# A change to a kernel

A Trainium2 kernel in Tile for eight cores. Each change is traced through the code before it is run; then its result is given, and at the end why.

## The inputs

From the reference program:

~~~python
D_MODEL = 1024
BATCH = 1
SEQ = 256
DEPTH = 2
N_MEM = 256
BLOCK_Q = 128
EPS = 1e-6
ROPE_THETA = 10000.0
DA_HEADS = 4
DA_DIM = 64
DA_QK = DA_HEADS * 2 * DA_DIM
DA_V = DA_HEADS * 2 * DA_DIM
SB_HEADS = 4
SB_DIM = 128
SB_W = SB_HEADS * SB_DIM
GD_HEADS = 4
GD_DIM = 128
GD_W = GD_HEADS * GD_DIM
GD_CONV = 4
GD_CHUNK = 64
N_BRANCH = 3
IN_SPLITS = (DA_QK, DA_QK, DA_V, SB_W, SB_W, SB_W, GD_W, GD_W, GD_W, GD_W, GD_HEADS, GD_HEADS, N_BRANCH * D_MODEL)
D_IN = 2 * DA_QK + DA_V + 3 * SB_W + 4 * GD_W + 2 * GD_HEADS + N_BRANCH * D_MODEL
X_HEADS = 4
X_DIM = 128
X_W = X_HEADS * X_DIM
D_FF_DENSE = 2816
N_EXPERTS = 8
TOP_K = 2
D_FF_EXPERT = 3584
N_DENSE_LAYERS = (DEPTH + 1) // 2
N_MOE_LAYERS = DEPTH // 2
kernel_name = 'hybrid_diff_stickbreak_deltanet_moe'
~~~

The reference program's inputs, by name, type and shape, before any split over the cores:

~~~text
x: bfloat16 [1, 256, 1024]
mem: bfloat16 [1, 256, 1024]
norm_mix: bfloat16 [2, 1024]
w_in: bfloat16 [2, 1024, 8200]
gd_conv: bfloat16 [2, 4, 1536]
lam_q1: bfloat16 [2, 64]
lam_k1: bfloat16 [2, 64]
lam_q2: bfloat16 [2, 64]
lam_k2: bfloat16 [2, 64]
da_subln: bfloat16 [2, 128]
gd_a_log: bfloat16 [2, 4]
gd_dt_bias: bfloat16 [2, 4]
gd_norm: bfloat16 [2, 128]
w_br_a: bfloat16 [2, 512, 1024]
w_br_b: bfloat16 [2, 512, 1024]
w_br_c: bfloat16 [2, 512, 1024]
w_out: bfloat16 [2, 1024, 1024]
norm_x: bfloat16 [2, 1024]
norm_mem: bfloat16 [2, 1024]
w_q_x: bfloat16 [2, 1024, 512]
w_kv_x: bfloat16 [2, 1024, 1024]
w_o_x: bfloat16 [2, 512, 1024]
norm_ffn: bfloat16 [2, 1024]
w_gate_dense: bfloat16 [1, 1024, 2816]
w_up_dense: bfloat16 [1, 1024, 2816]
w_down_dense: bfloat16 [1, 2816, 1024]
w_router: bfloat16 [1, 1024, 8]
w_gate_exp: bfloat16 [1, 8, 1024, 3584]
w_up_exp: bfloat16 [1, 8, 1024, 3584]
w_down_exp: bfloat16 [1, 8, 3584, 1024]
norm_final: bfloat16 [1024]
~~~

## The kernel

This version passes the check below. Parts that the changes do not touch are left out, as marked.

~~~python
import math
import numpy as np
import ml_dtypes
import concourse.bass as bass
import concourse.tile as tile
from concourse import mybir
BF = mybir.dt.bfloat16
F16 = mybir.dt.float16
F32 = mybir.dt.float32
I32 = mybir.dt.int32
A = mybir.AluOpType
AF = mybir.ActivationFunctionType
AX = mybir.AxisListType
ALL = ("core_a", "core_b", "hbm")
GRP = [list(range(8))]
EPS = 1e-6
NEG = -1.0e30
RS128 = 128.0 ** -0.5
def input_shard_spec():
    return {
        "w_br_a": (None, None, ALL),
        "w_br_b": (None, None, ALL),
# ... lines 23 to 36 left out
def _tables():
# ... lines 38 to 46 left out
        same = (i[:, None] // (2 * s)) == (i[None, :] // (2 * s))
# ... lines 48 to 63 left out
    C = np.zeros((128, 256), np.float32)
    S = np.zeros((128, 256), np.float32)
    for p in range(128):
        C[p] = c[:, p % 32]
# ... lines 68 to 70 left out
    t["iota"] = np.tile(np.arange(256, dtype=np.float32)[None], (128, 1))
    t["eye8"] = np.eye(8, dtype=np.float32)
    return t
def kernel(tc, ins, outs):
# ... lines 75 to 82 left out
    def table(name, dt):
        key = (name, dt)
        if key not in tb:
            arr = tabs[name]
            if dt == BF:
                arr = arr.astype(ml_dtypes.bfloat16)
            elif dt == F16:
                arr = arr.astype(np.float16)
            tb[key] = nc.inline_tensor(np.ascontiguousarray(arr), name=f"tab_{name}_{dt.name if hasattr(dt, 'name') else dt}".replace(".", "_"))
        return tb[key]
    from contextlib import ExitStack
    es = ExitStack()
    with es:
        reg = es.enter_context(tc.sbuf_pool(name="reg", bufs=1))
        pp = es.enter_context(tc.psum_pool(name="ps", bufs=4))
        flip = [0]
        def PS(shape, dt=F32, tag=None):
            if tag is None:
                flip[0] ^= 1
                tag = "go"[flip[0]]
            return pp.tile(shape, dt, tag="ps" + tag, name="ps" + tag)
        def PG(shape, dt=F32):
            return PS(shape, dt, "g")
        def PO(shape, dt=F32):
            return PS(shape, dt, "o")
        KB = 1024
        SLOT = 24 * KB
        BYTES = {BF: 2, F16: 2, F32: 4, I32: 4}
        def R(shape, dt, name, off):
            return reg.tile(shape, dt, name=name, offset=off)
        class Area:
            def __init__(self, base, limit):
                self.base, self.cur, self.limit, self.memo = base, base, limit, {}
            def __call__(self, shape, dt, name, tag=None):
                tag = tag or name
# ... lines 118 to 120 left out
                n = (n + 31) // 32 * 32
                if tag not in self.memo:
                    self.memo[tag] = (self.cur, n)
                    self.cur += n
                    assert self.cur <= self.limit, (name, self.cur, self.limit)
                off, size = self.memo[tag]
                assert n <= size, (name, n, size)
                return R(shape, dt, name, off)
        LOW = 7 * SLOT
        TOP = LOW + 39 * KB + 768
        CT = Area(LOW, LOW + 11 * KB)
        MA = Area(LOW + 11 * KB, TOP)
        MIX = Area(5 * SLOT, 7 * SLOT)
        FFA = Area(5 * SLOT, 7 * SLOT)
        agC = MA([128, 8, 296], BF, "agC0", "agC")
        MB = Area(LOW + 11 * KB + 4736, TOP)
        AG = {"agA", "agB", "agC", "agD"}
        class _W:
            cur = MIX
        area = _W()
        def W(shape, dt, name, tag=None):
            if tag in AG and area.cur is not MB or tag == "agC":
                return MA(shape, dt, name, tag)
            return area.cur(shape, dt, name, tag)
        mm = nc.tensor.matmul
        act = nc.scalar.activation
        V = nc.vector
        G = nc.gpsimd
        nc.scalar.preload_act_table_set("natural_log_exp_and_others")
        def after(ins, prev):
            tc.add_manual_dep(ins.ins, prev.ins.name, mybir.DependencyInfo(mybir.DependencyClass.Sync, mybir.DependencyReason.DATA), reason="pace")
        pace = []
        def bulk(out, in_, depth=3):
            d = nc.sync.dma_start(out=out, in_=in_)
            if len(pace) >= depth:
                after(d, pace[-depth])
            pace.append(d)
# ... lines 158 to 160 left out
        U = CT([128, 128], F32, "U")
        lneg = MA([128, 128], F32, "lneg")
        lvl = MA([128, 7, 128], F16, "lvl")
        msb = MA([128, 2, 128], BF, "msb")
        mda = MA([128, 256], BF, "mda")
        rope = MA([128, 512], F32, "rope")
        iota = CT([128, 256], F32, "iota")
        onesb = CT([128, 128], BF, "onesb")
        onesf = CT([128, 256], F32, "onesf")
        onehot = CT([128, 8], F32, "onehot")
        epsc = CT([128, 1], F32, "epsc")
        onec = CT([128, 1], F32, "onec")
        cb = MA([128, 4, 128], BF, "cb")
        rows = R([8, 128], BF, "rows", 4 * SLOT + 12 * KB + 0)
        rowb = R([25, 128], BF, "rowb", 4 * SLOT + 12 * KB + 256)
        rowc = R([24, 128], BF, "rowc", 4 * SLOT + 12 * KB + 512)
        gt = CT([128, 33], F32, "gt")
        gtc = CT([128, 24], F32, "gtc")
        lamv = MIX([128, 4, 2, 64], BF, "lamv")
        lamp = MIX([128, 2, 2, 64], F32, "lamp")
        lams = MIX([128, 2, 2], F32, "lams")
        neglam = MA([128, 2], F32, "neglam")
        subg = MA([128, 2], F32, "subg")
        alog = MA([128, 2, 2], BF, "alog")
        nexpA = MA([128, 2], F32, "nexpA")
        sgn = MA([128, 2, 2], F32, "sgn")
        dtv = MA([128, 2, 2, 2], F32, "dtv")
        gfin = CT([128, 1024], BF, "gfin")
        wr = CT([128, 8], BF, "wr")
        wrf = CT([128, 8], F32, "wrf")
        diag = MA([128, 12, 128], F16, "diag")
        xin = R([128, 2, 1024], BF, "xin", 3 * SLOT)
        memin = R([128, 2, 1024], BF, "memin", 3 * SLOT + 4 * KB)
        memg = [R([128, 8, 256], F16, "memg%d" % l, 3 * SLOT + 8 * KB + l * 4 * KB) for l in range(2)]
        xg0 = R([128, 8, 256], F16, "xg0", 3 * SLOT + 16 * KB)
        xown = R([128, 2, 128], BF, "xown", 3 * SLOT + 20 * KB)
        S = nc.sync
        S.dma_start(out=rows[0:8, :], in_=ins["norm_mix"][0].rearrange("(a p) -> a p", p=128))
        for b in range(2):
            S.dma_start(out=xin[:, b, :], in_=ins["x"][0, b * 128:(b + 1) * 128, :])
        S.dma_start(out=cb[:], in_=table("cb", BF)[:, :].rearrange("p (a q) -> p a q", a=4))
        for s3 in (1, 0, 2):
            S.dma_start(out=rowc[s3 * 4:s3 * 4 + 4, :], in_=ins["gd_conv"][0, :, bass.ds(s3 * 512 + g * 128, 128)])
        for l in range(2):
            G.dma_start(out=alog[:, 0, l:l + 1], in_=ins["gd_a_log"][l:l + 1, bass.ds(g, 1)].to_broadcast([128, 1]))
            G.dma_start(out=alog[:, 1, l:l + 1], in_=ins["gd_dt_bias"][l:l + 1, bass.ds(g, 1)].to_broadcast([128, 1]))
        G.dma_start(out=rowb[0:16, :], in_=ins["norm_mem"][:, :].rearrange("l (a p) -> (l a) p", p=128))
        G.dma_start(out=rowb[16:18, :], in_=ins["da_subln"][:, :])
        G.dma_start(out=rowb[18:20, :], in_=ins["gd_norm"][:, :])
        G.dma_start(out=rowb[20:21, :], in_=ins["norm_mix"][1:2, bass.ds(pid * 128, 128)])
        G.dma_start(out=rowb[21:23, :], in_=ins["norm_x"][:, :])
        G.dma_start(out=rowb[23:25, :], in_=ins["norm_ffn"][:, :])
# ... lines 213 to 220 left out
        def load_layer_win(l, base):
            d = {}
            DM = (lambda out, in_: bulk(out, in_, 2)) if l else (lambda out, in_: nc.sync.dma_start(out=out, in_=in_))
            wgd = R([128, 4, 8, 128], BF, f"wgd{l}", base)
            wab = R([128, 8, 8], BF, f"wab{l}", base + 8 * KB)
            wv = R([128, 8, 2, 128], BF, f"wv{l}", base + 8 * KB + 128)
            wsb = R([128, 2, 8, 128], BF, f"wsb{l}", base + 12 * KB + 128)
            wda = R([128, 2, 8, 128], BF, f"wda{l}", base + 16 * KB + 128)
            wga = R([128, 3, 8, 128], BF, f"wga{l}", base + 20 * KB + 128)
            wdsw = R([128, 2, 8, 128], BF, f"wdsw{l}", base + 26 * KB + 128)
            def ld(dst, off):
                DM(out=dst, in_=win[l, :, bass.ds(off, 128)].rearrange("(k p) n -> p k n", p=128))
            for i, o in enumerate((3584, 3072)):
                ld(wgd[:, i], o + g * 128)
            if l == 0:
                nc.sync.dma_start(out=lvl[:], in_=table("lvl", F16)[:, :, :])
            DM(out=wab[:], in_=win[l, :, 5120:5128].rearrange("(k p) n -> p k n", p=128))
            ld(wgd[:, 2], 4096 + g * 128)
            ld(wsb[:, 0], 1536 + g * 128)
            ld(wsb[:, 1], 2048 + g * 128)
            if l == 0:
                nc.sync.dma_start(out=msb[:], in_=table("msb", BF)[hs, :].rearrange("p (b q) -> p b q", b=2))
            ld(wv[:, :, 0, :], 2560 + g * 128)
            ld(wv[:, :, 1, :], 1024 + g * 128)
            if l == 0:
                nc.sync.dma_start(out=rope[:], in_=table("rope", F32)[:, :])
                nc.sync.dma_start(out=mda[:], in_=table("mda", BF)[hs, :])
                for i, nme in enumerate(("lam_q1", "lam_k1", "lam_q2", "lam_k2")):
                    nc.sync.dma_start(out=lamv[:, i], in_=ins[nme][:, :].rearrange("l d -> (l d)").unsqueeze(0).to_broadcast([128, 128]).rearrange("p (l d) -> p l d", l=2))
            ld(wda[:, 0], 0 + g * 128)
            ld(wda[:, 1], 512 + g * 128)
            ld(wgd[:, 3], 4608 + g * 128)
            d.update(wgd=wgd, wab=wab, wv=wv, wsb=wsb, wda=wda, wga=wga, wdsw=wdsw, ldg=lambda: [ld(wga[:, i], 5128 + i * 1024 + pid * 128) for i in range(3)])
            return d
        def load_layer_small(l, base):
            d = {}
            DM = (lambda out, in_: bulk(out, in_, 2)) if l else (lambda out, in_: nc.sync.dma_start(out=out, in_=in_))
            wbr = R([128, 3, 4, 128], BF, f"wbr{l}", base)
            wo = R([128, 8, 128], BF, f"wo{l}", base + 3 * KB)
            wq = R([128, 8, 128], BF, f"wq{l}", base + 5 * KB)
            wox = R([128, 4, 128], BF, f"wox{l}", base + 7 * KB)
            for i, nme in enumerate(("w_br_a", "w_br_b", "w_br_c")):
                DM(out=wbr[:, i], in_=ins[nme][l].rearrange("(k p) n -> p k n", p=128))
            DM(out=wo[:], in_=ins["w_out"][l].rearrange("(k p) n -> p k n", p=128))
            DM(out=wq[:], in_=ins["w_q_x"][l].rearrange("(k p) n -> p k n", p=128))
            DM(out=wox[:], in_=ins["w_o_x"][l].rearrange("(k p) n -> p k n", p=128))
            d.update(wbr=wbr, wo=wo, wq=wq, wox=wox)
            return d
        def load_wkv(l):
            wkv = R([128, 2, 8, 128], BF, f"wkv{l}", 4 * SLOT + 4 * KB + l * 4 * KB)
            for i in range(2):
                nc.sync.dma_start(out=wkv[:, i], in_=ins["w_kv_x"][l, :, bass.ds(i * 512 + g * 128, 128)].rearrange("(k p) n -> p k n", p=128))
            return wkv
        lw[0] = load_layer_win(0, 0)
        V.memset(onesb[:], 1.0)
# ... lines 276 to 281 left out
        lw[0]["ldg"]()
        lw[0].update(load_layer_small(0, 32 * KB))
        S.dma_start(out=xown[:], in_=ins["x"][0, :, bass.ds(pid * 128, 128)].rearrange("(b p) d -> p b d", p=128))
        nc.sync.dma_start(out=memin[:], in_=ins["mem"][0].rearrange("(b p) d -> p b d", p=128))
        wkvs = [load_wkv(0), load_wkv(1)]
        FC = [(0, 128), (128, 128), (256, 96)]
        wfg = R([128, 8, 352], BF, "wfg", 2 * SLOT)
        wfu = R([128, 8, 352], BF, "wfu", 2 * SLOT + 5632)
        wfd = R([128, 3, 1024], BF, "wfd", 2 * SLOT + 11264)
        nc.sync.dma_start(out=wfg[:], in_=ins["w_gate_dense"][0].rearrange("(k p) n -> p k n", p=128))
        nc.sync.dma_start(out=wfu[:], in_=ins["w_up_dense"][0].rearrange("(k p) n -> p k n", p=128))
        for i, (o, n) in enumerate(FC):
            nc.sync.dma_start(out=wfd[0:n, i, :], in_=ins["w_down_dense"][0, o:o + n, :])
        S.dma_start(out=onehot[:], in_=table("eye8", F32)[bass.ds(pid, 1), :].to_broadcast([128, 8]))
        S.dma_start(out=iota[:], in_=table("iota", F32)[:, :])
        S.dma_start(out=gfin[:], in_=ins["norm_final"][:].unsqueeze(0).to_broadcast([128, 1024]))
        S.dma_start(out=wr[:], in_=ins["w_router"][0])
        for l in (1,):
            for s3 in range(3):
                S.dma_start(out=rowc[l * 12 + s3 * 4:l * 12 + s3 * 4 + 4, :], in_=ins["gd_conv"][l, :, bass.ds(s3 * 512 + g * 128, 128)])
        def moe_load(i):
            sl = [4, 3, 2, 0, 1, 5, 6][i]
            a = R([128, 8, 512], BF, f"mg{i}", sl * SLOT)
            b = R([128, 8, 512], BF, f"mu{i}", sl * SLOT + 8 * KB)
            c = R([128, 4, 1024], BF, f"md{i}", sl * SLOT + 16 * KB)
            for q in range(4):
                bulk(a[:, q * 2:q * 2 + 2], ins["w_gate_exp"][0, 0, q * 256:(q + 1) * 256, i * 512:(i + 1) * 512].rearrange("(k p) n -> p k n", p=128))
            for q in range(4):
                bulk(b[:, q * 2:q * 2 + 2], ins["w_up_exp"][0, 0, q * 256:(q + 1) * 256, i * 512:(i + 1) * 512].rearrange("(k p) n -> p k n", p=128))
            for q in range(4):
                bulk(c[:, q], ins["w_down_exp"][0, 0, i * 512 + q * 128:i * 512 + (q + 1) * 128, :])
            mg_.append(a), mu_.append(b), md_.append(c)
        mg_, mu_, md_ = [], [], []
        psg = PG([128, 8], BF)
        nc.tensor.transpose(psg[:], rows[:], identb[0:8, 0:8])
        V.tensor_copy(gt[:, 0:8], psg[:])
        def gains_conv(l):
            ps = PO([128, 24], BF)
            if l == 0:
                nc.tensor.transpose(ps[:, 0:12], rowc[0:12, :], identb[0:12, 0:12])
            else:
                nc.tensor.transpose(ps[:, 0:24], rowc[0:24, :], identb[0:24, 0:24])
            V.tensor_copy(gtc[:, l * 12:l * 12 + 12], ps[:, l * 12:l * 12 + 12])
        def gains_b():
            ps = PO([128, 25], BF)
            nc.tensor.transpose(ps[:], rowb[:], identb[0:25, 0:25])
            V.tensor_copy(gt[:, 8:33], ps[:])
        def gcol(i):
            return gt[:, i:i + 1]
        def rsqrt_act(dst, src, scale):
            act(dst, src, AF.Ln, bias=epsc[:], scale=scale)
            act(dst, dst, AF.Exp, scale=-0.5)
        def sigmoid_act(dst, yc, n=128):
            act(dst, yc, AF.Exp, scale=-1.0)
            act(dst, dst, AF.Ln, bias=onec[0:n])
            act(dst, dst, AF.Exp, scale=-1.0)
        def bcast_rstd(rtok, dst):
            ps = PS([128, 2, 128])
            for b in range(2):
                dg = W([128, 128], F32, "dg", "dg%d" % b)
                V.tensor_scalar(dg[:], identf[:], rtok[:, b:b + 1], None, op0=A.mult)
                mm(ps[:, b, :], onesf[:, 0:128], dg[:], start=True, stop=True)
            V.tensor_copy(dst[:], ps[:].rearrange("p b q -> p (b q)"))
        cnt = [0]
        def exchange(dst, src, pat, kind):
            with tc.collective(replica_groups=GRP, shared_outs=[dst], sems=1) as cc:
                (rs,) = cc.sems
                inc = cc.remote_dma_broadcast_einops(dst, src, remote_sem=rs, **{kind: pat})
                cc.wait_inc(rs, inc, acquire=[dst])
        def dt_prep():
            act(nexpA[:], alog[:, 0, :], AF.Exp)
            V.tensor_scalar(nexpA[:], nexpA[:], -1.0, None, op0=A.mult)
            for l in range(2):
                V.tensor_copy(dtv[:, l, :, 0], alog[:, 1, l:l + 1].to_broadcast([128, 2]))
        def lam_prep():
            G.tensor_tensor(lamp[:], lamv[:, 0:4:2].rearrange("p a l d -> p l a d"), lamv[:, 1:4:2].rearrange("p a l d -> p l a d"), op=A.mult)
            V.tensor_reduce(lams[:], lamp[:], axis=AX.X, op=A.add)
            act(lams[:], lams[:], AF.Exp)
            V.tensor_tensor(neglam[:], lams[:, :, 1], lams[:, :, 0], op=A.subtract)
            LI = [0.8 - 0.6 * math.exp(-0.3 * l) for l in range(2)]
            for l in range(2):
                V.tensor_scalar(neglam[:, l:l + 1], neglam[:, l:l + 1], -LI[l], None, op0=A.add)
                V.tensor_scalar(subg[:, l:l + 1], gcol(24 + l), 1.0 - LI[l], None, op0=A.mult)
        mssq = W([128, 2], F32, "mssq")
        mjunk = R([128, 1024], BF, "mjunk", 4 * SLOT)
        mrt = MA([128, 2], F32, "mrt")
        mrb = W([128, 256], F32, "mrb")
        kT = MA([128, 2, 256], F16, "kT")
        vM = MA([128, 2, 2, 128], F16, "vM")
        def mem_prep():
            for b in range(2):
                act(mjunk[:], memin[:, b, :], AF.Square, accum_out=mssq[:, b:b + 1])
            rsqrt_act(mrt[:], mssq[:], 1.0 / 1024)
            bcast_rstd(mrt, mrb)
            for k in range(8):
                ps = PO([128, 2, 128], BF)
                for b in range(2):
                    nc.tensor.transpose(ps[:, b, :], memin[:, b, k * 128:(k + 1) * 128], identb[:])
                V.tensor_scalar(memg[0][:, k, :], ps[:].rearrange("p b q -> p (b q)"), gcol(8 + k), None, op0=A.mult)
                act(memg[1][:, k, :], ps[:].rearrange("p b q -> p (b q)"), AF.Copy, scale=gcol(16 + k))
        def mem_kv(l):
            w = wkvs[l]
            ps = PS([128, 256])
            for k in range(8):
                mm(ps[:], w[:, 0, k, :], memg[l][:, k, :], start=(k == 0), stop=(k == 7))
            V.tensor_tensor(kT[:, l, :], ps[:], mrb[:], op=A.mult)
            for b in range(2):
                ps = PS([128, 128])
                for k in range(8):
                    mm(ps[:], memg[l][:, k, b * 128:(b + 1) * 128], w[:, 1, k, :], start=(k == 0), stop=(k == 7))
                act(vM[:, l, b, :], ps[:], AF.Copy, scale=mrt[:, b:b + 1])
# ... lines 393 to 395 left out
        xssq = W([128, 2], F32, "xssq")
        xjunk = R([128, 1024], BF, "xjunk", 4 * SLOT + 2 * KB)
        for b in range(2):
            act(xjunk[:], xin[:, b, :], AF.Square, accum_out=xssq[:, b:b + 1])
        for k in range(8):
            ps = PS([128, 2, 128], BF)
            for b in range(2):
                nc.tensor.transpose(ps[:, b, :], xin[:, b, k * 128:(k + 1) * 128], identb[:])
            if k in (2, 5):
                act(xg0[:, k, :], ps[:].rearrange("p b q -> p (b q)"), AF.Copy, scale=gcol(k))
            else:
                V.tensor_scalar(xg0[:, k, :], ps[:].rearrange("p b q -> p (b q)"), gcol(k), None, op0=A.mult)
        rsqrt_act(rt[:], xssq[:], 1.0 / 1024)
        bcast_rstd(rt, rb)
        gains_conv(0)
        def own_x():
            ps = PO([128, 2, 128], BF)
            for b in range(2):
                nc.tensor.transpose(ps[:, b, :], xown[:, b, :], identb[:])
            V.tensor_copy(xs[:], ps[:].rearrange("p b q -> p (b q)"))
        pre = MA([128, 3, 260], F16, "pre")
        V.memset(pre[:, :, 0:4], 0.0)
        qz = MA([128, 2, 128], F16, "qz")
        V.memset(qz[:], 0.0)
        def mixer(l, xall, fill=None, mid=None):
            w = lw[l]
            wgd, wab, wv, wsb, wda, wga, wdsw = (w[n] for n in ("wgd", "wab", "wv", "wsb", "wda", "wga", "wdsw"))
            def xgk(k):
                return xall[:, k, :]
            for s3 in (1, 0, 2):
                for j in range(4):
                    (V if j % 2 and l == 0 else G).tensor_scalar(diag[:, s3 * 4 + j, :], identh[:], gtc[:, l * 12 + s3 * 4 + j:l * 12 + s3 * 4 + j + 1], None, op0=A.mult)
            def proj(wt, pool=PO, own=False):
                ps = pool([128, 128 if own else 256])
                for k in range(8):
                    mm(ps[:], wt[:, k, :], xgk(k)[:, hs] if own else xgk(k), start=(k == 0), stop=(k == 7))
                return ps
            yc = [W([128, 256], F32, "yc%d" % i) for i in range(3)]
            sg = [W([128, 256], F32, "sc%d" % i) for i in range(3)]
            def conv(i):
                ps = proj(wgd[:, i], PG)
                V.tensor_tensor(pre[:, i, 4:260], ps[:], rb[:], op=A.mult)
                s3 = (1, 0, 2)[i]
                pc = PG([128, 256])
                for j in range(4):
                    mm(pc[:], diag[:, s3 * 4 + j, :], pre[:, i, 1 + j:257 + j], start=(j == 0), stop=(j == 3))
                V.tensor_scalar(yc[i][:], pc[:], -44.0, None, op0=A.max)
            def l2n(i):
                y = yc[i]
                V.tensor_tensor(y[:], y[:], sg[i][:], op=A.mult)
                sq = W([128, 256], BF, "sq%d" % i)
                V.tensor_tensor(sq[:], y[:], y[:], op=A.mult)
                psn = PG([128, 256])
                mm(psn[:], onesb[:], sq[:], start=True, stop=True)
                rsqrt_act(sg[i][:], psn[:], 1.0)
            conv(0)
            ab2 = W([128, 8, 2], BF, "ab2")
            V.tensor_copy(ab2[:], wab[:, :, bass.ds(g, 2, 4)])
            psab = PG([128, 2, 2])
            for b in range(2):
                for k in range(8):
                    mm(psab[:, b, :], xgk(k)[:, b * 128:(b + 1) * 128], ab2[:, k, :], start=(k == 0), stop=(k == 7))
            sigmoid_act(sg[0][:], yc[0][:])
            yab = W([128, 2, 2], F32, "yab")
            sab = W([128, 2, 2], F32, "sab")
# ... lines 461 to 465 left out
            act(sab[:], sab[:], AF.Ln, bias=onec[:])
            V.scalar_tensor_tensor(sab[:], yab[:], 0.0, sab[:], op0=A.max, op1=A.add)
            gc = W([128, 2], F32, "gc")
            V.tensor_scalar(gc[:], sab[:, :, 0], nexpA[:, l:l + 1], None, op0=A.mult)
# ... lines 470 to 473 left out
            l2n(0)
            psj = PG([128, 2])
            mm(psj[:, 0:1], U[:], gc[:, 0:1], start=True, stop=True)
            mm(psj[:, 1:2], onesf[:, 0:128], gc[:, 0:1], start=True, stop=False)
            mm(psj[:, 1:2], U[:], gc[:, 1:2], start=False, stop=True)
            bj = W([128, 2], F32, "bj")
            V.scalar_tensor_tensor(bj[:], sab[:, :, 1], -1.0, psj[:], op0=A.mult, op1=A.subtract)
            psE = PG([128, 3, 128])
            mm(psE[:, 0, :], gbc[:, 0, :], U[:], start=True, stop=False)
            mm(psE[:, 0, :], identb[:], mtri, start=False, stop=True)
# ... lines 484 to 488 left out
            E = W([128, 3, 128], F32, "E")
            act(E[:, 0:2, :], psE[:, 0:2, :], AF.Exp, bias=bj[:, 0:1])
            act(E[:, 2, :], psE[:, 2, :], AF.Exp, bias=bj[:, 1:2])
            kn = W([128, 256], F16, "kn")
            V.tensor_tensor(kn[:], yc[0][:], sg[0][:], op=A.mult)
            psG = PG([128, 3, 128])
            mm(psG[:, 0:2, :], kn[:, 0:128], kn[:], start=True, stop=True)
            mm(psG[:, 2, :], kn[:, 128:256], kn[:, 128:256], start=True, stop=True)
            NT = W([128, 3, 128], F16, "NT")
            V.scalar_tensor_tensor(NT[:], psG[:], -1.0, E[:], op0=A.mult, op1=A.mult)
            NTd = NT[:, 0:3:2, :]
            TT = W([128, 2, 128], F16, "TTa")
# ... lines 501 to 503 left out
            for k in range(6):
                (V if k == 0 else G).tensor_tensor(NTm[:, k], NTd, lvl[:, k + 1:k + 2, :].to_broadcast([128, 2, 128]), op=A.mult)
            sigmoid_act(sg[1][:], yc[1][:])
            l2n(1)
            qn = W([128, 256], F16, "qn")
            V.scalar_tensor_tensor(qn[:], yc[1][:], RS128, sg[1][:], op0=A.mult, op1=A.mult)
            conv(2)
            sigmoid_act(sg[2][:], yc[2][:])
            vT = W([128, 256], F16, "vT")
            V.tensor_tensor(vT[:], yc[2][:], sg[2][:], op=A.mult)
            pst = PG([128, 2, 128], F16)
            for b in range(2):
                nc.tensor.transpose(pst[:, b, :], TT[:, b, :], identh[:])
            T = W([128, 2, 128], F16, "Ta")
            V.tensor_copy(T[:], pst[:])
            def ev(dst, ps):
                V.tensor_copy(dst[:, 0, :], ps[:, 0, :])
                act(dst[:, 1, :], ps[:, 1, :], AF.Copy)
            for k in range(6):
                psX = PG([128, 2, 128])
                for b in range(2):
                    mm(psX[:, b, :], NTm[:, k, b, :], T[:, b, :], start=True, stop=True)
                X = W([128, 2, 128], F16, "X", "X%d" % (k % 2))
# ... lines 527 to 537 left out
                if k < 5:
                    T = W([128, 2, 128], F16, "T", "T%s" % ("b" if k % 2 == 0 else "a"))
                    ev(T, psT)
                TT = W([128, 2, 128], F16, "TT", "TT%s" % ("b" if k % 2 == 0 else "a"))
# ... lines 542 to 550 left out
            AT = W([128, 3, 128], F16, "AT")
# ... lines 552 to 706 left out
        def send_x(gi, dt, tag):
            snd = CT([128, 132], F32, "snd" + tag, "snd")
            act(snd[:, 0:128].bitcast(dt), xs[:], AF.Copy, scale=gcol(gi))
            V.tensor_tensor(sqx[:], xs[:], xs[:], op=A.mult)
            ps = PS([128, 2])
            for b in range(2):
                mm(ps[:, b:b + 1], sqx[:, b * 128:(b + 1) * 128], onesb[:, 0:1], start=True, stop=True)
            V.memset(snd[:, 130:132], 0.0)
            V.tensor_copy(snd[:, 128:130], ps[:])
            rcv = W([128, 8, 132], F32, "rcv" + tag, "agC")
            exchange(rcv[:], snd[:], "R p f -> S p R f", "repeat")
            ss = W([128, 2], F32, "ss")
            V.tensor_reduce(ss[:], rcv[:, :, 128:130].rearrange("p r b -> p b r"), axis=AX.X, op=A.add)
            rsqrt_act(rt[:], ss[:], 1.0 / 1024)
            return rcv[:, :, 0:128].bitcast(dt)
        def xattn(l, rcv, dt):
            w = lw[l]
            psq = PS([128, 128])
            for k in range(8):
                mm(psq[:], w["wq"][:, k, :], rcv[:, k, hs], start=(k == 0), stop=(k == 7))
            qx = W([128, 128], dt, "qx%d" % l, "qx")
            V.tensor_copy(qx[:], psq[:])
            psS = PS([128, 256])
            mm(psS[:], qx[:], kT[:, l, :], start=True, stop=True)
            scl = W([128, 1], F32, "scl")
            V.tensor_scalar(scl[:], rt[:, bass.ds(half, 1)], RS128, None, op0=A.mult)
            mx = W([128, 1], F32, "mxx")
            V.tensor_reduce(mx[:], psS[:], axis=AX.X, op=A.max)
            V.scalar_tensor_tensor(mx[:], mx[:], -1.0, scl[:], op0=A.mult, op1=A.mult)
            pe = W([128, 256], F32, "pex")
            sm = W([128, 1], F32, "smx")
            act(pe[:], psS[:], AF.Exp, bias=mx[:], scale=scl[:], accum_out=sm[:])
            V.reciprocal(sm[:], sm[:])
            pn = W([128, 256], F16, "pn")
            V.tensor_scalar(pn[:], pe[:], sm[:], None, op0=A.mult)
            pst = PS([128, 2, 128], F16)
            for b in range(2):
                nc.tensor.transpose(pst[:, b, :], pn[:, b * 128:(b + 1) * 128], identh[:])
            pT = W([128, 2, 128], F16, "pT")
            V.tensor_copy(pT[:], pst[:])
            pso = PS([128, 128])
            for b in range(2):
                mm(pso[:], vM[:, l, b, :], pT[:, b, :], start=(b == 0), stop=(b == 1))
            ox = W([128, 128], F16, "ox")
            V.tensor_copy(ox[:], pso[:])
            oxg = W([128, 8, 128], F16, "oxg", "agA")
            exchange(oxg[:], ox[:], "R p f -> S p R f", "repeat")
            psx = PS([128, 2, 128])
            for h in range(4):
                mm(psx[:], w["wox"][:, h, :], oxg[:, 2 * h:2 * h + 2, :], start=(h == 0), stop=(h == 3))
            V.tensor_tensor(xs[:], xs[:], psx[:].rearrange("p b q -> p (b q)"), op=A.add)
        def ffn0(rcv):
            bcast_rstd(rt, rb)
            hid = W([128, 3, 256], BF, "hid")
            for i, (o, n) in enumerate(FC):
                pg = PS([128, 256])
                pu = PS([128, 256])
                for k in range(8):
                    mm(pg[0:n, :], wfg[:, k, o:o + n], rcv[:, k, :], start=(k == 0), stop=(k == 7))
                for k in range(8):
                    mm(pu[0:n, :], wfu[:, k, o:o + n], rcv[:, k, :], start=(k == 0), stop=(k == 7))
                gN = W([128, 256], F32, "gN", "gN%d" % (i % 2))
                uN = W([128, 256], F32, "uN", "uN%d" % (i % 2))
                V.tensor_tensor(gN[0:n, :], pg[0:n, :], rb[0:n, :], op=A.mult)
                V.tensor_scalar(gN[0:n, :], gN[0:n, :], -44.0, None, op0=A.max)
                gS = W([128, 256], F32, "gS", "gS%d" % (i % 2))
                sigmoid_act(gS[0:n, :], gN[0:n, :], n)
                V.tensor_tensor(gN[0:n, :], gN[0:n, :], gS[0:n, :], op=A.mult)
                V.tensor_tensor(uN[0:n, :], pu[0:n, :], rb[0:n, :], op=A.mult)
                V.tensor_tensor(hid[0:n, i, :], gN[0:n, :], uN[0:n, :], op=A.mult)
            part = W([128, 8, 256], BF, "part", "agB")
            for d in range(0, 8, 2):
                ps = PS([128, 2, 256])
                for dd in range(2):
                    for i, (o, n) in enumerate(FC):
                        mm(ps[:, dd, :], wfd[0:n, i, (d + dd) * 128:(d + dd + 1) * 128], hid[0:n, i, :], start=(i == 0), stop=(i == 2))
                if d % 4 == 0:
                    V.tensor_copy(part[:, d:d + 2, :], ps[:])
                else:
                    act(part[:, d:d + 2, :], ps[:], AF.Copy)
            rp = W([128, 8, 256], BF, "rp", "agA")
            exchange(rp[:], part[:], "R p S f -> S p R f", "rearrange")
            ps = PS([128, 256])
            for r in range(8):
                mm(ps[:], identb[:], rp[:, r, :], start=(r == 0), stop=(r == 7))
            V.tensor_tensor(xs[:], xs[:], ps[:], op=A.add)
        def fill0():
            own_x()
            mem_prep()
            mem_kv(0)
            mem_kv(1)
        def mid0():
            gains_b()
            lam_prep()
        dt_prep()
        mixer(0, xg0[:], fill0, mid0)
        gains_conv(1)
        V.tensor_copy(wrf[:], wr[:])
        lw[1] = load_layer_win(1, 0)
        lw[1]["ldg"]()
        lw[1].update(load_layer_small(1, 32 * KB))
        rcv = send_x(29, F16, "x0")
        xattn(0, rcv, F16)
        rcv = send_x(31, F16, "f0")
        moe_load(0)
        moe_load(1)
        area.cur = FFA
        ffn0(rcv)
        moe_load(2)
        rcv = send_x(28, BF, "m1")
        bcast_rstd(rt, rb)
        area.cur = MIX
        mixer(1, rcv)
        rcv2 = send_x(30, BF, "x1")
        xattn(1, rcv2, BF)
        area.cur = MB
        for i in range(3, 7):
            moe_load(i)
        x2g = W([128, 256], F32, "x2g")
        V.tensor_scalar(x2g[:], xs[:], gcol(32), None, op0=A.mult)
        x2h = W([128, 256], BF, "x2h")
        G.tensor_copy(x2h[:], x2g[:])
        V.tensor_tensor(sqx[:], xs[:], xs[:], op=A.mult)
        snd = CT([128, 148], F32, "sndm", "snd2")
        V.memset(snd[:, 146:148], 0.0)
        psr = PS([128, 2, 9])
        for b in range(2):
            mm(psr[:, b, 0:8], x2g[:, b * 128:(b + 1) * 128], wrf[:], start=True, stop=True)
            mm(psr[:, b, 8:9], sqx[:, b * 128:(b + 1) * 128], onesb[:, 0:1], start=True, stop=True)
        V.tensor_copy(snd[:, 128:146], psr[:].rearrange("p b e -> p (b e)"))
        pst = PS([128, 2, 128], BF)
        for b in range(2):
            nc.tensor.transpose(pst[:, b, :], x2h[:, b * 128:(b + 1) * 128], identb[:])
        act(snd[:, 0:128].bitcast(BF), pst[:].rearrange("p b q -> p (b q)"), AF.Copy)
        rcm = W([128, 8, 148], F32, "rcm", "agC")
        exchange(rcm[:], snd[:], "R p f -> S p R f", "repeat")
        psxt = PS([128, 2, 128])
        for b in range(2):
            nc.tensor.transpose(psxt[:, b, :], xs[:, b * 128:(b + 1) * 128], identf[:])
# ... lines 846 to 853 left out
        for b in range(2):
            V.max(m8[:, b, :], lgs[:, b, :])
        le = W([128, 2, 8], F32, "le")
        V.tensor_tensor(le[:], lgs[:], onehot[:].unsqueeze(1).to_broadcast([128, 2, 8]), op=A.mult)
        l1 = W([128, 2], F32, "l1")
        V.tensor_reduce(l1[:], le[:], axis=AX.X, op=A.add)
        cw = W([128, 6, 2], F32, "cw")
        V.tensor_tensor(cw[:, 0, :], m8[:, :, 1], m8[:, :, 0], op=A.subtract)
        act(cw[:, 0, :], cw[:, 0, :], AF.Exp)
        V.tensor_scalar(cw[:, 1, :], cw[:, 0, :], 1.0, None, op0=A.add)
        V.reciprocal(cw[:, 1, :], cw[:, 1, :])
        V.tensor_tensor(cw[:, 0, :], cw[:, 0, :], cw[:, 1, :], op=A.mult)
        V.tensor_tensor(cw[:, 1, :], cw[:, 1, :], cw[:, 0, :], op=A.subtract)
        V.tensor_tensor(cw[:, 2, :], l1[:], m8[:, :, 0], op=A.is_ge)
        V.tensor_tensor(cw[:, 3, :], l1[:], m8[:, :, 1], op=A.is_ge)
        V.tensor_tensor(cw[:, 1, :], cw[:, 1, :], cw[:, 2, :], op=A.mult)
        V.tensor_tensor(cw[:, 1, :], cw[:, 1, :], cw[:, 0, :], op=A.add)
        V.tensor_tensor(cw[:, 1, :], cw[:, 1, :], cw[:, 3, :], op=A.mult)
        V.tensor_tensor(cw[:, 4, :], rt[:], cw[:, 3, :], op=A.mult)
        psp = PS([128, 4])
        sel = cw[:, 3, :]
        mm(psp[:, 0:1], U[:], sel[:, 0:1], start=True, stop=True)
        mm(psp[:, 1:2], onesf[:, 0:128], sel[:, 0:1], start=True, stop=False)
        mm(psp[:, 1:2], U[:], sel[:, 1:2], start=False, stop=True)
        mm(psp[:, 2:3], onesf[:, 0:128], sel[:, 0:1], start=True, stop=False)
        mm(psp[:, 2:3], onesf[:, 0:128], sel[:, 1:2], start=False, stop=True)
        pos = W([128, 2], F32, "pos")
        V.tensor_scalar(pos[:], psp[:, 0:2], -1.0, None, op0=A.add)
        cnti = W([128, 1], I32, "cnti")
        V.tensor_copy(cnti[:], psp[:, 2:3])
        mpart = W([128, 8, 2, 128], BF, "mpart")
        def moe_block(blk):
            P = W([128, 2, 128], F16, "P")
            Pw = W([128, 2, 128], F16, "Pw")
            for b in range(2):
                V.tensor_scalar(P[:, b, :], iota[:, blk * 128:(blk + 1) * 128], pos[:, b:b + 1], cw[:, 4, b:b + 1], op0=A.is_equal, op1=A.mult)
                V.tensor_scalar(Pw[:, b, :], iota[:, blk * 128:(blk + 1) * 128], pos[:, b:b + 1], cw[:, 1, b:b + 1], op0=A.is_equal, op1=A.mult)
            hg = W([128, 8, 128], BF, "hg")
            for kk in range(2):
                ps = PS([128, 4, 128])
                for k4 in range(4):
                    k = kk * 4 + k4
                    for b in range(2):
                        mm(ps[:, k4, :], rcm[:, k, 0:128].bitcast(BF)[:, b * 128:(b + 1) * 128], P[:, b, :], start=(b == 0), stop=(b == 1))
                (V.tensor_copy if kk == 0 else G_copy)(hg[:, kk * 4:kk * 4 + 4, :], ps[:])
            pst = PS([128, 2, 128], F16)
            for b in range(2):
                nc.tensor.transpose(pst[:, b, :], Pw[:, b, :], identh[:])
            PwT = W([128, 2, 128], F16, "PwT")
            V.tensor_copy(PwT[:], pst[:])
            hidm = W([128, 28, 128], BF, "hidm")
            for i in range(7):
                pg = PO([128, 4, 128])
                pu = PO([128, 4, 128])
                for f in range(4):
                    for k in range(8):
                        mm(pg[:, f, :], mg_[i][:, k, f * 128:(f + 1) * 128], hg[:, k, :], start=(k == 0), stop=(k == 7))
                for f in range(4):
                    for k in range(8):
                        mm(pu[:, f, :], mu_[i][:, k, f * 128:(f + 1) * 128], hg[:, k, :], start=(k == 0), stop=(k == 7))
                sg = W([128, 512], F32, "sg", "sg%d" % (i % 2))
                yg = W([128, 512], F32, "yg", "yg")
                V.tensor_scalar(yg[:], pg[:].rearrange("p f t -> p (f t)"), -44.0, None, op0=A.max)
                sigmoid_act(sg[:], yg[:])
                G.tensor_tensor(sg[:], sg[:], yg[:], op=A.mult)
                V.tensor_tensor(hidm[:, i * 4:i * 4 + 4, :].rearrange("p f t -> p (f t)"), sg[:], pu[:].rearrange("p f t -> p (f t)"), op=A.mult)
            psy = [PG([128, 512]), PG([128, 512])]
            for i in range(7):
                for f in range(4):
                    for n in range(2):
                        mm(psy[n][:], hidm[:, i * 4 + f, :], md_[i][:, f, n * 512:(n + 1) * 512], start=(i == 0 and f == 0), stop=(i == 6 and f == 3))
            y = W([128, 1024], BF, "y", "hg")
            V.tensor_copy(y[:, 0:512], psy[0][:])
            act(y[:, 512:1024], psy[1][:], AF.Copy)
            for b in range(2):
                for n in range(2):
                    ps = PS([128, 4, 128])
                    mm(ps[:].rearrange("p f t -> p (f t)"), PwT[:, b, :], y[:, n * 512:(n + 1) * 512], start=True, stop=True)
                    dst = mpart[:, n * 4:n * 4 + 4, b, :]
                    if blk == 0:
                        (V.tensor_copy if n == 0 else G_copy)(dst, ps[:])
                    else:
                        V.tensor_tensor(dst, dst, ps[:], op=A.add)
        def G_copy(o, i):
            act(o, i, AF.Copy)
        moe_block(0)
        cv = nc.values_load(cnti[0:1, 0:1], min_val=0, max_val=256)
        with tc.If(cv > 128):
            moe_block(1)
        nc.scalar.preload_act_table_set("natural_log_exp_and_others")
        rpm = R([128, 8, 2, 128], BF, "rpm", 0)
        exchange(rpm[:].rearrange("p r b f -> p r (b f)"), mpart[:].rearrange("p r b f -> p r (b f)"), "R p S f -> S p R f", "rearrange")
        ps = PS([128, 256])
        for r in range(8):
            mm(ps[:], identb[:], rpm[:, r].rearrange("p b f -> p (b f)"), start=(r == 0), stop=(r == 7))
        V.tensor_tensor(xtok[:].rearrange("p b f -> p (b f)"), xtok[:].rearrange("p b f -> p (b f)"), ps[:], op=A.add)
        fs = CT([128, 132], F32, "fs", "snd")
        V.memset(fs[:, 130:132], 0.0)
        G.tensor_copy(fs[:, 0:128].bitcast(BF), xtok[:].rearrange("p b f -> p (b f)"))
        fj = W([128, 2, 128], F32, "fj")
        fss = W([128, 2], F32, "fss")
        for b in range(2):
            act(fj[:, b, :], xtok[:, b, :], AF.Square, accum_out=fss[:, b:b + 1])
        V.tensor_copy(fs[:, 128:130], fss[:])
        fr = R([128, 8, 132], F32, "fr", 8 * KB)
        exchange(fr[:], fs[:], "R p f -> S p R f", "repeat")
        V.tensor_reduce(fss[:], fr[:, :, 128:130].rearrange("p r b -> p b r"), axis=AX.X, op=A.add)
        rsqrt_act(rt[:], fss[:], 1.0 / 1024)
        fo = R([128, 2, 1024], BF, "fo", 16 * KB)
        for b in range(2):
            V.scalar_tensor_tensor(fo[:, b, :].rearrange("p (r f) -> p r f", r=8), fr[:, :, b * 64:(b + 1) * 64].bitcast(BF), rt[:, b:b + 1], gfin[:].rearrange("p (r f) -> p r f", r=8), op0=A.mult, op1=A.mult)
            nc.sync.dma_start(out=out[0, b * 128:(b + 1) * 128, :], in_=fo[:, b, :])
~~~

## The check

Each version is built for the chip and then run in the instruction-level simulator with its race detector on. The run must end, and the outputs must be finite and agree with the reference within bounds. A version can fail by a data race, a semaphore race, a deadlock, NaN or inf, wrong values, a read of memory that it has not written, or a refusal by the build. The simulator fills memory that was never written with NaN and refuses most reads of bytes that still belong to an earlier tile. Tile gives a tile its slot at its first write; tiles of one tag take their slots in the order in which the code first writes them, while other ready work may be reordered; a deadlock over slots is found when the kernel is built.

## Change 1, to the kernel above

~~~diff
--- before.py
+++ after.py
@@ -188,7 +188,9 @@
         gfin = CT([128, 1024], BF, "gfin")
         wr = CT([128, 8], BF, "wr")
         wrf = CT([128, 8], F32, "wrf")
-        diag = MA([128, 12, 128], F16, "diag")
+        MA.memo["diag"] = (MA.cur, 3 * KB)
+        XA = Area(MA.cur, MA.cur + 3 * KB)
+        MA.cur += 3 * KB
         xin = R([128, 2, 1024], BF, "xin", 3 * SLOT)
         memin = R([128, 2, 1024], BF, "memin", 3 * SLOT + 4 * KB)
         memg = [R([128, 8, 256], F16, "memg%d" % l, 3 * SLOT + 8 * KB + l * 4 * KB) for l in range(2)]
@@ -300,7 +302,7 @@
             for s3 in range(3):
                 S.dma_start(out=rowc[l * 12 + s3 * 4:l * 12 + s3 * 4 + 4, :], in_=ins["gd_conv"][l, :, bass.ds(s3 * 512 + g * 128, 128)])
         def moe_load(i):
-            sl = [4, 3, 2, 0, 1, 5, 6][i]
+            sl = [4, 3, 2, 0, 5, 6, 1][i]
             a = R([128, 8, 512], BF, f"mg{i}", sl * SLOT)
             b = R([128, 8, 512], BF, f"mu{i}", sl * SLOT + 8 * KB)
             c = R([128, 4, 1024], BF, f"md{i}", sl * SLOT + 16 * KB)
@@ -422,6 +424,7 @@
             wgd, wab, wv, wsb, wda, wga, wdsw = (w[n] for n in ("wgd", "wab", "wv", "wsb", "wda", "wga", "wdsw"))
             def xgk(k):
                 return xall[:, k, :]
+            diag = MA([128, 12, 128], F16, "diag%d" % l, "diag")
             for s3 in (1, 0, 2):
                 for j in range(4):
                     (V if j % 2 and l == 0 else G).tensor_scalar(diag[:, s3 * 4 + j, :], identh[:], gtc[:, l * 12 + s3 * 4 + j:l * 12 + s3 * 4 + j + 1], None, op0=A.mult)
@@ -805,6 +808,7 @@
         lw[1] = load_layer_win(1, 0)
         lw[1]["ldg"]()
         lw[1].update(load_layer_small(1, 32 * KB))
+        area.cur = XA
         rcv = send_x(29, F16, "x0")
         xattn(0, rcv, F16)
         rcv = send_x(31, F16, "f0")
@@ -813,15 +817,19 @@
         area.cur = FFA
         ffn0(rcv)
         moe_load(2)
+        area.cur = XA
         rcv = send_x(28, BF, "m1")
+        area.cur = MIX
         bcast_rstd(rt, rb)
-        area.cur = MIX
         mixer(1, rcv)
+        moe_load(3)
+        area.cur = XA
         rcv2 = send_x(30, BF, "x1")
+        moe_load(4)
+        moe_load(5)
         xattn(1, rcv2, BF)
         area.cur = MB
-        for i in range(3, 7):
-            moe_load(i)
+        moe_load(6)
         x2g = W([128, 256], F32, "x2g")
         V.tensor_scalar(x2g[:], xs[:], gcol(32), None, op0=A.mult)
         x2h = W([128, 256], BF, "x2h")
@@ -882,64 +890,72 @@
         cnti = W([128, 1], I32, "cnti")
         V.tensor_copy(cnti[:], psp[:, 2:3])
         mpart = W([128, 8, 2, 128], BF, "mpart")
-        def moe_block(blk):
+        def moe_gather(blk):
             P = W([128, 2, 128], F16, "P")
             Pw = W([128, 2, 128], F16, "Pw")
             for b in range(2):
                 V.tensor_scalar(P[:, b, :], iota[:, blk * 128:(blk + 1) * 128], pos[:, b:b + 1], cw[:, 4, b:b + 1], op0=A.is_equal, op1=A.mult)
-                V.tensor_scalar(Pw[:, b, :], iota[:, blk * 128:(blk + 1) * 128], pos[:, b:b + 1], cw[:, 1, b:b + 1], op0=A.is_equal, op1=A.mult)
             hg = W([128, 8, 128], BF, "hg")
             for kk in range(2):
-                ps = PS([128, 4, 128])
+                ps = PO([128, 4, 128])
                 for k4 in range(4):
                     k = kk * 4 + k4
                     for b in range(2):
                         mm(ps[:, k4, :], rcm[:, k, 0:128].bitcast(BF)[:, b * 128:(b + 1) * 128], P[:, b, :], start=(b == 0), stop=(b == 1))
                 (V.tensor_copy if kk == 0 else G_copy)(hg[:, kk * 4:kk * 4 + 4, :], ps[:])
-            pst = PS([128, 2, 128], F16)
+            for b in range(2):
+                V.tensor_scalar(Pw[:, b, :], iota[:, blk * 128:(blk + 1) * 128], pos[:, b:b + 1], cw[:, 1, b:b + 1], op0=A.is_equal, op1=A.mult)
+            pst = PG([128, 2, 128], F16)
             for b in range(2):
                 nc.tensor.transpose(pst[:, b, :], Pw[:, b, :], identh[:])
             PwT = W([128, 2, 128], F16, "PwT")
             V.tensor_copy(PwT[:], pst[:])
-            hidm = W([128, 28, 128], BF, "hidm")
+            return hg, PwT
+        def moe_ffn(blk, hg, PwT, C):
+            hidm = W([128, 28, C], BF, "hidm")
             for i in range(7):
-                pg = PO([128, 4, 128])
-                pu = PO([128, 4, 128])
+                pg = PO([128, 4, C])
+                pu = PO([128, 4, C])
                 for f in range(4):
                     for k in range(8):
-                        mm(pg[:, f, :], mg_[i][:, k, f * 128:(f + 1) * 128], hg[:, k, :], start=(k == 0), stop=(k == 7))
+                        mm(pg[:, f, :], mg_[i][:, k, f * 128:(f + 1) * 128], hg[:, k, 0:C], start=(k == 0), stop=(k == 7))
                 for f in range(4):
                     for k in range(8):
-                        mm(pu[:, f, :], mu_[i][:, k, f * 128:(f + 1) * 128], hg[:, k, :], start=(k == 0), stop=(k == 7))
-                sg = W([128, 512], F32, "sg", "sg%d" % (i % 2))
-                yg = W([128, 512], F32, "yg", "yg")
-                V.tensor_scalar(yg[:], pg[:].rearrange("p f t -> p (f t)"), -44.0, None, op0=A.max)
-                sigmoid_act(sg[:], yg[:])
-                G.tensor_tensor(sg[:], sg[:], yg[:], op=A.mult)
-                V.tensor_tensor(hidm[:, i * 4:i * 4 + 4, :].rearrange("p f t -> p (f t)"), sg[:], pu[:].rearrange("p f t -> p (f t)"), op=A.mult)
-            psy = [PG([128, 512]), PG([128, 512])]
+                        mm(pu[:, f, :], mu_[i][:, k, f * 128:(f + 1) * 128], hg[:, k, 0:C], start=(k == 0), stop=(k == 7))
+                sg = W([128, 4, C], F32, "sg", "sg%d" % (i % 2))
+                act(sg[:], pg[:], AF.Silu)
+                V.tensor_tensor(hidm[:, i * 4:i * 4 + 4, :], sg[:], pu[:], op=A.mult)
+            psy = [PG([C, 512]), PG([C, 512])]
             for i in range(7):
                 for f in range(4):
                     for n in range(2):
                         mm(psy[n][:], hidm[:, i * 4 + f, :], md_[i][:, f, n * 512:(n + 1) * 512], start=(i == 0 and f == 0), stop=(i == 6 and f == 3))
-            y = W([128, 1024], BF, "y", "hg")
+            y = W([C, 1024], BF, "y")
             V.tensor_copy(y[:, 0:512], psy[0][:])
             act(y[:, 512:1024], psy[1][:], AF.Copy)
-            for b in range(2):
-                for n in range(2):
-                    ps = PS([128, 4, 128])
-                    mm(ps[:].rearrange("p f t -> p (f t)"), PwT[:, b, :], y[:, n * 512:(n + 1) * 512], start=True, stop=True)
+            for n in range(2):
+                for b in range(2):
+                    ps = PO([128, 4, 128])
+                    mm(ps[:].rearrange("p f t -> p (f t)"), PwT[0:C, b, :], y[:, n * 512:(n + 1) * 512], start=True, stop=True)
                     dst = mpart[:, n * 4:n * 4 + 4, b, :]
                     if blk == 0:
-                        (V.tensor_copy if n == 0 else G_copy)(dst, ps[:])
+                        (V.tensor_copy if b == 0 else G_copy)(dst, ps[:])
                     else:
                         V.tensor_tensor(dst, dst, ps[:], op=A.add)
         def G_copy(o, i):
             act(o, i, AF.Copy)
-        moe_block(0)
         cv = nc.values_load(cnti[0:1, 0:1], min_val=0, max_val=256)
-        with tc.If(cv > 128):
-            moe_block(1)
+        hg, PwT = moe_gather(0)
+        with tc.If(cv > 96) as cond:
+            nc.scalar.preload_act_table_set("silu_and_others")
+            moe_ffn(0, hg, PwT, 128)
+            with tc.If(cv > 128):
+                nc.scalar.preload_act_table_set("silu_and_others")
+                hg2, PwT2 = moe_gather(1)
+                moe_ffn(1, hg2, PwT2, 128)
+        with cond.Else():
+            nc.scalar.preload_act_table_set("silu_and_others")
+            moe_ffn(0, hg, PwT, 96)
         nc.scalar.preload_act_table_set("natural_log_exp_and_others")
         rpm = R([128, 8, 2, 128], BF, "rpm", 0)
         exchange(rpm[:].rearrange("p r b f -> p r (b f)"), mpart[:].rearrange("p r b f -> p r (b f)"), "R p S f -> S p R f", "rearrange")
~~~

### Trace

1. Hunks in order.
 - `diag` loses its up-front tile. `MA.memo["diag"]` reserves 3 KB, and `XA` covers the same bytes.
 - `sl` becomes `[4, 3, 2, 0, 5, 6, 1]`.
 - `mixer` makes `diag%d` under tag `diag`.
 - `area.cur = XA` surrounds the `send_x`/`xattn` calls. `bcast_rstd` before mixer 1 now uses MIX.
 - `moe_load(3)` follows mixer 1, loads 4 and 5 come before `xattn(1)`, and load 6 comes after it.
 - `moe_block` splits into `moe_gather` and `moe_ffn` with width C, `AF.Silu`, no `yg`, and `y` under its own tag. The PSUM tags become fixed.
 - The call becomes a three-way branch: `If(cv > 96)`, a nested `If(cv > 128)`, and `Else` with C = 96.

2. Does XA fit? `ss` 32, `qx` 256, `scl` 32, `mxx` 32, `pex` 1024, `smx` 32, `pn` 512, `pT` 512 and `ox` 256 sum to 2688 of 3072 bytes. `rcv` (agC) and `oxg` (agA) go to `MA` through the `AG` test in `W`, since `XA` is not `MB`. `dg` is never made under XA, because `area.cur = MIX` now precedes `bcast_rstd(rt, rb)`. It fits.

3. Are XA and diag ever live together? `diag0` is last read by the `conv` calls of mixer 0, and XA tiles are first written in `send_x(29)` after it. `diag1` takes 12·128·2 = 3072 bytes, equal to the reserved size. Its first write in mixer 1 follows `ss` of "m1", whose last reader is `rsqrt_act`. `send_x(30)` follows the last `diag1` read. All 12 rows are written by `for s3 in (1, 0, 2)` with four j each. The lifetimes are disjoint in program order.

4. Are the early loads safe? Load 3 takes slot 0, bytes 0 to 24 KB, which hold `wgd` through part of `wga`; these are used only in `mixer`. Loads 4 and 5 take slots 5 and 6, the MIX range. `send_x` and `xattn(1)` now put temporaries in XA, `rcv2` is in agC, and `kT` and `vM` are in `MA`. `sqx`, `xs` and `rt` are made on unprinted lines, but `sqx` and `xs` are used after slots 5 and 6 were filled in the passing version too, so a MIX home would already have clashed there. Load 6 takes slot 1, which holds `wq` (37 KB) and `wox` (39 KB), and it is issued after `xattn(1)`. List indices stay in order because the calls run 0 to 6. `bulk` only links each DMA to an earlier one. Nothing here points forward.

5. Does `MB` grow? `yg` removes 2048 bytes and the separate `y` adds 1024·2 = 2048. `hidm` (7168) and `sg0`/`sg1` (2048 each) are first sized with C = 128, since that call is traced first; C = 96 then needs 5376 and 1536, below `size`. The total is unchanged.

6. PSUM and operands at C = 96: `pg` is 4·96·4 = 1536 bytes, inside one 2 KiB bank. Tags g and o hold four banks each, eight in all. Groups for each f finish before the next `start`, so a cleared bit region hurts no open group, in line with the Trainium skill's PSUM page on `first_mm`. `psy` [96, 512] comes from `hidm` [128, 96]. `PwT[0:C, b, :]` against `y` [96, 512] contracts 96 rows. The `hidm` multiply has one PSUM input, `pu`. All are legal.

7. Values: with cv ≤ 96, positions run 0 to 95, and `hg[:, k, 0:C]` and `PwT[0:C]` cover them. Unselected tokens have weight 0. With 97 to 128 the wide call runs alone, and above 128 the second block adds into `mpart`. Each runtime path writes all of `mpart`: n = 0, 1 and b = 0, 1 give four pieces.

8. Silu: the set is loaded in each branch and `natural_log_exp_and_others` is restored after. `Copy` is a filler in every set according to the Trainium skill's ScalarE page, so `G_copy` is served. The skill lists Silu as a function but does not name `silu_and_others` among its example sets. This stays a small doubt.

9. Tile lifetimes over the branches. `hg, PwT = moe_gather(0)` writes `hg` and `PwT` before the If. The trace then visits the If body: `moe_ffn(0, hg, PwT, 128)` reads them. Then `hg2, PwT2 = moe_gather(1)` makes new tiles with `W([128, 8, 128], BF, "hg")` and `W([128, 2, 128], F16, "PwT")`. The memo returns the same offsets in a pool of `bufs=1`, so `hg2` lies on `hg` and `PwT2` on `PwT`. After that, the Else body runs `moe_ffn(0, hg, PwT, 96)` and reads the first tiles again.

10. What must `hg2`'s first write wait for? The slot passes on when `hg` is released, and a release depends on every accessor of the tile. The accessors include the Else matmuls `mm(pg[:, f, :], ..., hg[:, k, 0:C], ...)`, traced later. Could those be scheduled ahead? An If body is a discrete unit whose instructions do not mix with outside ones, and Else must directly follow its If. So the copy into `hg2` inside the nested If needs a release that only comes after Else, while Else cannot be placed until the If body is complete. That is a cycle over the slot.

11. Does mutual exclusion at run time dissolve it? On the chip only one branch runs, so no data would be lost; but slots are assigned statically, and no printed line releases `hg` per branch or gives `hg2` another tag. `PwT2` has the same cycle. In the old code `moe_block(1)` took its tiles after block 0's last reader, so no reader followed the reuse.

12. Other reuses in the branches: `P` and `Pw` of block 0 are read only in `moe_gather(0)`, so they are free. `hidm`, `sg` and `y` are new tiles per call with no later reader of the earlier one. `mpart` is one tile written in both branches and read after, with no reallocation between.

13. Weighing: space, values and early loads close. The `hg`/`PwT` reuse between a read in If and a read in Else is met while the build schedules, independent of data. The forecast is a slot deadlock at the build; the remaining doubt is whether offset tiles in exclusive branches are treated more leniently.

Verdict before the run: it deadlocks (chance of passing: 24 in 100).

### Result

The version deadlocked.

~~~text
concourse.bass_interp.DeadlockException: Deadlock detected!
Tile hg_2746 (needed by I-2740, BassTileConditionalBlock from kernel.py::952) is waiting for a slot of tag 'offset=195136 bytes=2048 bufs=1 align_bytes=32' of pool 'reg' (bufs=1); all of that tag's slots are held by hg_2153.
If the tiles on a line above must be live at the same time, raise bufs= for their tag or give some of them another tag.
If tiles on the same bytes must be live at the same time, give one of them other bytes, for example with offset= or a larger ring window.
Core 0 deadlocked waiting for tile slot hg_2746 (space=SB, bytes=262144, tag=Some("offset=195136 bytes=2048 bufs=1 align_bytes=32_reg_134")) in instruction I-2740
~~~

## Trying a fix

Steps 9 and 10 found this fault: hg_2746 is `hg2`, wanted inside the nested If I-2740, and hg_2153 is the `hg` that Else still reads. Block 1 needs other dead bytes for both `hg` and `PwT`; `y` (2048) and `x2h` (512) have exactly those sizes.

~~~diff
--- before.py
+++ after.py
@@ -896,5 +896,5 @@
             for b in range(2):
                 V.tensor_scalar(P[:, b, :], iota[:, blk * 128:(blk + 1) * 128], pos[:, b:b + 1], cw[:, 4, b:b + 1], op0=A.is_equal, op1=A.mult)
-            hg = W([128, 8, 128], BF, "hg")
+            hg = W([128, 8, 128], BF, "hg", "hg" if blk == 0 else "y")
             for kk in range(2):
                 ps = PO([128, 4, 128])
@@ -909,5 +909,5 @@
             for b in range(2):
                 nc.tensor.transpose(pst[:, b, :], Pw[:, b, :], identh[:])
-            PwT = W([128, 2, 128], F16, "PwT")
+            PwT = W([128, 2, 128], F16, "PwT", "PwT" if blk == 0 else "x2h")
             V.tensor_copy(PwT[:], pst[:])
             return hg, PwT
~~~

The `y` of block 0 has its last reader in `moe_ffn(0, hg, PwT, 128)`, before `moe_gather(1)`; `hg2` is last read before the `y` of block 1. `x2h` is last read before the branches. No Else reader remains on either reused slot, and `MB` grows by nothing. Risks left are the first write of `mpart` inside an arm, reuse of `hidm` across arms, and the name `silu_and_others`; they weigh moderately. Chance of passing: 77 in 100.

The patched version passed the check.

The run confirms that, with `hg2` on the bytes of `y` and `PwT2` on those of `x2h`, the slots are granted; it was not run on a chip and tests neither line alone. The patch cures the fault and keeps the whole change, but the copy into `hg2` now waits for the last reader of block 0's `y`. "No Else reader remains on either reused slot" is too wide: Else also reads bytes of the slot of `y`, but through a `y` that it first writes itself, so the tile which `hg2` replaces has no reader left there. "Block 1 needs other dead bytes" is too strong: writing block 1's values into the first tiles would ask for no second slot.

## Why change 1 failed

The rule comes from Tile's release of a tile after all its accessors, together with conditional blocks that are scheduled whole: a tile first written inside an If cannot take a slot whose holder is still read in the Else. That the Else arm is the outstanding reader is read from the code. In the original kernel, `moe_block(1)` came after the last reader of block 0's `hg`, with no Else.

On a chip. The build stops while the instructions are being ordered, so no program exists and nothing reaches a chip.

The trace in hindsight. Steps 9 and 10 decided it, and both hold. Step 11's question, whether exclusive arms soften the rule, is settled by the message: they did not for `hg`. Step 9's placing of `PwT2` on `PwT` is sound, though the failing run names only `hg_2746`; the patched version moves both. Step 4 on `sqx`, `xs` and `rt` rested on left-out lines and on an argument from the passing version. Step 8's doubt over `silu_and_others`, the `XA`/`diag` lifetimes of step 3 and the early loads of step 4 are not settled by the failing build, but the patched version keeps those lines and passed the same check.

To carry over. When a straight body is split into If and Else arms in Tile, check each tile written before the If and read in Else: a new tile of the same `bufs=1` slot first written inside the If cannot get that slot.
